# A change to a kernel

A Trainium2 kernel in raw Bass. Each change is traced through the code before it is run; then its result is given, and at the end why.

## The inputs

From the reference program:

~~~python
D_MODEL = 1024
BATCH = 1
SEQ = 1024
DEPTH = 1
DEC_BATCH = 1
DEC_SEQ = 1024
PAST_LEN = 128
MIX_WIDTH = D_MODEL
ATTN_WIDTH = MIX_WIDTH // 2
POOL_WIDTH = MIX_WIDTH - ATTN_WIDTH
HEAD_DIM = 64
N_HEADS = ATTN_WIDTH // HEAD_DIM
N_KV_HEADS = 2
GQA_GROUP = N_HEADS // N_KV_HEADS
KV_WIDTH = N_KV_HEADS * HEAD_DIM
ROT_PAIRS = HEAD_DIM // 4
ROPE_THETA = 10000.0
GRID_W = 64
Q_BLOCK = 128
POOL_WINDOWS = (2, 4, 8, 16)
N_POOL_GROUPS = len(POOL_WINDOWS)
POOL_GROUP_W = POOL_WIDTH // N_POOL_GROUPS
IN_WIDTH = ATTN_WIDTH + 2 * KV_WIDTH + POOL_WIDTH
N_EXPERTS = 16
CAPACITY_FACTOR = 2
D_FF = 2048
LN_EPS = 1e-5
RMS_EPS = 1e-6
ALPHA = (2.0 * DEPTH) ** 0.25
BETA = (8.0 * DEPTH) ** -0.25
kernel_name = "hybrid_attn_pool_ec_moe_encoder"
_drawn_inputs = setup_inputs
def setup_inputs(seed: int = 0) -> dict:
    key = jax.random.key(seed)
    ks = jax.random.split(key, 20)
    f32 = jnp.float32
    nrm = lambda k, shape, s: jax.random.normal(k, shape, f32) * s
    return {
        "x_prompt": jax.random.normal(ks[0], (BATCH, SEQ, D_MODEL), f32),
        "x_sample": jax.random.normal(ks[1], (DEC_BATCH, DEC_SEQ, D_MODEL), f32),
        "ln_in_g": 1.0 + nrm(ks[2], (D_MODEL,), 0.02),
        "ln_in_b": nrm(ks[3], (D_MODEL,), 0.02),
        "w_in": nrm(ks[4], (DEPTH, D_MODEL, IN_WIDTH), D_MODEL ** -0.5),
        "q_norm_g": 1.0 + nrm(ks[5], (DEPTH, HEAD_DIM), 0.02),
        "k_norm_g": 1.0 + nrm(ks[6], (DEPTH, HEAD_DIM), 0.02),
        "w_pool": nrm(ks[7], (DEPTH, N_POOL_GROUPS, POOL_GROUP_W, POOL_GROUP_W), POOL_GROUP_W ** -0.5),
        "pool_scale": 1.0 + nrm(ks[8], (DEPTH, POOL_WIDTH), 0.02),
        "w_out": nrm(ks[9], (DEPTH, MIX_WIDTH, D_MODEL), BETA * MIX_WIDTH ** -0.5),
        "ln1_g": 1.0 + nrm(ks[10], (DEPTH, D_MODEL), 0.02),
        "ln1_b": nrm(ks[11], (DEPTH, D_MODEL), 0.02),
        "w_router": nrm(ks[12], (DEPTH, D_MODEL, N_EXPERTS), D_MODEL ** -0.5),
        "w_gate": nrm(ks[13], (DEPTH, N_EXPERTS, D_MODEL, D_FF), D_MODEL ** -0.5),
        "w_up": nrm(ks[14], (DEPTH, N_EXPERTS, D_MODEL, D_FF), D_MODEL ** -0.5),
        "w_down": nrm(ks[15], (DEPTH, N_EXPERTS, D_FF, D_MODEL), BETA * D_FF ** -0.5),
        "ln2_g": 1.0 + nrm(ks[16], (DEPTH, D_MODEL), 0.02),
        "ln2_b": nrm(ks[17], (DEPTH, D_MODEL), 0.02),
    }
def setup_inputs(seed=0):
    import zlib
    import numpy as np
    out = dict(_drawn_inputs(seed))
    spreads = {}
    factors = {'ln_in_b': 2.867,
     'q_norm_g': 8.0,
     'k_norm_g': 8.0,
     'pool_scale': 7.677,
     'ln1_g': 2.688,
     'ln1_b': 2.755,
     'ln2_g': 2.855,
     'ln2_b': 2.874}
    for name, (base, spread) in spreads.items():
        noise = np.random.default_rng([zlib.crc32(name.encode()), seed]).standard_normal(out[name].shape)
        drawn = base * np.exp(spread * noise) if base else spread * noise
        out[name] = __import__('jax').numpy.asarray(drawn.astype(out[name].dtype))
    for name, factor in factors.items():
        out[name] = (out[name] * factor).astype(out[name].dtype)
    return out
~~~

## The kernel

This version passes the check below. Parts that the changes do not touch are left out, as marked.

~~~python
import numpy as np
from contextlib import ExitStack
import concourse.bass as bass
from concourse import mybir
def encoder_layer(nc, x, ln_in_g, ln_in_b, w_in, qk_gain, w_pool, pool_scale, w_out, ln1_g, ln1_b, w_router,
                  w_gate, w_up, w_down, ln2_g, ln2_b, rope_cos, rope_sin, pool_edge, eye, flip, out):
    f32, f32r, u32 = mybir.dt.float32, mybir.dt.float32r, mybir.dt.uint32
    ALU, ACT, AX = mybir.AluOpType, mybir.ActivationFunctionType, mybir.AxisListType
    P = 128
    TOK, D = x.shape
    GROUPS = 2
    SEQ = TOK // GROUPS
    KD = D // P
# ... lines 14 to 21 left out
    E, _, F = w_gate.shape
# ... lines 23 to 25 left out
    TILES = TOK // P
# ... lines 27 to 38 left out
    with ctx:
        def sem(name):
            return ctx.enter_context(nc.semaphore(name))
        def alloc(stack):
            return lambda name, shape, dt=f32: stack.enter_context(nc.sbuf_tensor(name, shape, dt))
        def palloc(stack):
            return lambda name, shape, dt=f32: stack.enter_context(nc.psum_tensor(name, shape, dt))
# ... lines 46 to 52 left out
        sb = alloc(ctx)
        ident = sb("ident", [P, P])
        gain_b = sb("gain_b", [P, 2, D])
        eps = sb("eps", [P, 2])
        alpha = sb("alpha", [P, 1])
        logits = sb("logits", [P, TILES, E])
        mv = sb("mv", [P, 2, 2])
# ... lines 60 to 65 stand in the diff
        q_raw = early[:, 0:GT * QC].rearrange("p (t c) -> p t c", c=QC)
        k_raw = early[:, GT * QC:GT * (QC + HD)].rearrange("p (t c) -> p t c", c=HD)
        v_raw = early[:, GT * (QC + HD):GT * (QC + 2 * HD)].rearrange("p (t c) -> p t c", c=HD)
        wo_raw = early[:, 0:W_RING * D].rearrange("p (k c) -> p k c", c=D)
        ident_r = sb("ident_r", [P, P], f32r)
        sa = ExitStack()
        sb, pb = alloc(sa), palloc(sa)
        PAIRS = TILES // 2
        win_h = sb("win_h", [P, KD, w_in.shape[1]], f32r)
        win_l = sb("win_l", [P, KD, w_in.shape[1]], f32r)
# ... lines 76 to 100 left out
        sb = alloc(keep)
# ... lines 102 to 107 left out
        sb, pb = alloc(sB), palloc(sB)
# ... lines 109 to 138 left out
        sb, pb = alloc(sc), palloc(sc)
# ... lines 140 to 142 left out
        wr_sb = sb("wr_sb", [P, KD, E])
# ... lines 144 to 146 left out
        hid = sb("hid", [P, 2, D])
        acc = sb("acc", [P, 2, D])
        ht = sb("ht", [P, KD, P])
        ps_o = [pb(f"ps_o{i}", [P, D]) for i in range(2)]
        ps_ht = pb("ps_ht", [P, KD, P])
        ps_l = pb("ps_l", [P, 512])
        sc.close()
        keep.close()
        c_const = sem("c_const")
        WO_SLOTS = W_RING + 3
        WO_EARLY = 3
        wo_slot = [wo_raw[:, i, :] for i in range(W_RING)] + [a[:, 0:D] for a in (upad, win_a, win_b)]
        wo_in = [sem(f"wo_in{i}") for i in range(WO_SLOTS)]
        wo_hi, wo_lo = sem("wo_hi"), sem("wo_lo")
# ... lines 161 to 166 stand in the diff
                                                         sem("l_done"), sem("l_ready"))
        se = ExitStack()
        sb, pb = alloc(se), palloc(se)
        RING = 4
        CHUNK = KD * 2 * P
        w_raw = sb("w_raw", [P, RING, CHUNK])
# ... lines 173 to 177 left out
        x_h = sb("x_h", [P, KD, C2], f32r)
        x_l = sb("x_l", [P, KD, C2], f32r)
        xg = sb("xg", [P, GROUPS, D])
        ysb = sb("ysb", [P, GROUPS, D])
# ... lines 182 to 185 left out
        LN_QUARTER = TILES // 4
        ln_more = sb("ln_more", [P, LN_SLOTS - GROUPS - W_RING, D])
        ln_slot = ([xg[:, k, :] for k in range(GROUPS)] + [early[:, k * D:(k + 1) * D] for k in range(W_RING)]
                   + [ln_more[:, k, :] for k in range(LN_SLOTS - GROUPS - W_RING)])
        fmv = sb("fmv", [P, TILES, 2])
        square = ysb[:, 0, :]
        fsum = sb("fsum", [P, TILES])
        fsq = sb("fsq", [P, TILES])
# ... lines 194 to 206 stand in the diff
        top_f = sb("top_f", [ROWS, CAP])
        flip_sb = sb("flip_sb", [P, P])
        cols_vf = sb("cols_vf", [P, 2, ROWS])
        first_wins = sb("first_wins", [P, GROUPS, E])
        idx_diff = sb("idx_diff", [P, GROUPS, E])
        gate_w8 = sb("gate_w8", [P, GROUPS * E])
        idx_t = sb("idx_t", [P, GROUPS * E], u32)
        idx_g = sb("idx_g", [P, GROUPS], u32)
# ... lines 215 to 218 left out
        ps_y = [pb(f"ps_y{i}", [P, D]) for i in range(GROUPS)]
        ps_x = pb("ps_x", [P, 4, P])
        se.close()
        w_dma = [sem(f"w_dma{i}") for i in range(RING)]
        w_hi, w_lo = sem("w_hi"), sem("w_lo")
        cols_ready = sem("cols_ready")
        d_step, d_exp, d_aff = sem("d_step"), sem("d_exp"), sem("d_aff")
        top_ready, flip_in = sem("top_ready"), sem("flip_in")
        x_in_g = [sem(f"x_in_g{g}") for g in range(GROUPS)]
        xt_d, x_hi, x_lo = sem("xt_d"), sem("x_hi"), sem("x_lo")
# ... lines 229 to 247 left out
        XR = GROUPS * KD // 4
# ... lines 249 to 277 left out
        def stage_end(eng, n):
            eng.drain().then_inc(stage_over, 1)
# ... lines 280 to 290 left out
        def after_step(t, start):
            pv = t // 2 - 1 if t % 2 == 0 else None
            add = (t - 3) // 2 if t % 2 == 1 else None
# ... lines 294 to 297 left out
        def turns_of(last):
            found = []
            for t in range(NSTEP + (3 if last else 0)):
                found += before_step(t, last)
                _, add, back = after_step(t, False)
# ... lines 303 to 333 left out
        def _(sp):
# ... lines 335 to 354 left out
            def load_k(s, first):
                rows = bass.ds(at(sp, s * SEQ), SEQ)
# ... lines 357 to 359 left out
            def load_v(s, first):
                rows = bass.ds(at(sp, s * SEQ), SEQ)
# ... lines 362 to 364 left out
            def load_q(s, first):
                rows = bass.ds(at(sp, s * SEQ), SEQ)
# ... lines 367 to 369 left out
            def stage_a(b, first, last_b):
# ... lines 371 to 378 left out
                for hf in range(2):
                    j = 2 * b + hf
                    rows = [bass.ds(at(sp, j * (2 * P) + k * P), P)
# ... lines 382 to 432 left out
            def stage_c(b, first, last_b):
                rows = [bass.ds(at(sp, (2 * b + k) * P), P) for k in range(2 if last_b else 4)]
# ... lines 435 to 467 left out
            def stage_e(e, first, last_e):
                ex = bass.ds(e, 1)
                for c in range(NCHUNK):
                    if not (first and c < RING):
                        sp.wait_ge(w_lo, NCHUNK * e + c - RING + 1)
                    if c < NUP:
                        j, kh = divmod(c, 2)
# ... lines 475 to 493 left out
        def _(pe):
# ... lines 495 to 562 left out
            def scores(s, t, kt_at, early, q_number):
# ... lines 564 to 570 left out
                for c in range(SEQ // 512):
                    cols = slice(c * 512, (c + 1) * 512)
# ... lines 573 to 590 left out
            def stage_b(s, first, last_s):
# ... lines 592 to 628 left out
                for t in range(NSTEP + (3 if last_s else 0)):
# ... lines 630 to 638 left out
                    pv, add, bk = after_step(t, first)
# ... lines 640 to 656 left out
            def out_proj(i, sl, c, start, first_tile):
# ... lines 658 to 661 left out
                for k in range(KM):
                    if first_tile and c == 0:
                        pe.wait_ge(wo_lo, k + 1)
                    cols = slice(c * 512, (c + 1) * 512)
# ... lines 666 to 669 left out
            def h_transposes(i, sl, start):
                pe.wait_ge(h_ready, i + 1)
                if not start:
                    pe.wait_ge(ht_ready, i)
                for k in range(KD):
                    last = nc.tensor.transpose(ps_ht[:, k, :], hid[:, sl, k * P:(k + 1) * P], ident[:, :])
                last.then_inc(ht_done, 1)
            def router(i, start):
                pe.wait_ge(ht_ready, i + 1)
                if not start:
                    pe.wait_ge(l_ready, i)
                for k in range(KD):
                    last = nc.tensor.matmul(ps_l[:, 0:E], ht[:, k, :], wr_sb[:, k, :], start=k == 0, stop=k == KD - 1)
                last.then_inc(l_done, 1)
            def stage_c(b, first):
                for sl in range(2):
                    i = 2 * b + sl
                    out_proj(i, sl, 0, first, first and sl == 0)
                    if not first:
                        router(i - 2, first)
                    out_proj(i, sl, 1, first, first and sl == 0)
                    if not (first and sl == 0):
                        h_transposes(i - 1, 1 - sl, first)
            stage_c(0, True)
            pe.wait_ge(c_const, 48)
            for sl in range(2):
                out_proj(2 + sl, sl, 0, False, False)
                router(sl, sl == 0)
                out_proj(2 + sl, sl, 1, False, False)
                h_transposes(1 + sl, 1 - sl, False)
# ... lines 700 to 712 stand in the diff
            pe.wait_ge(flip_in, 16)
            pe.wait_ge(cols_ready, 1)
            nc.tensor.matmul(ps_x[:, 1, 0:2 * ROWS], flip_sb[:, :], cols_vf[:, :, :].rearrange("p c r -> p (c r)"),
                             start=True, stop=True).then_inc(d_step, 1)
            pe.wait_ge(top_ready, 2)
            def x_round(e, n, start):
                g, r = divmod(n, KD // 4)
                pe.wait_ge(x_in_g[g], 16 * (e + 1))
                if not start:
                    pe.wait_ge(x_lo, XR * e + n)
# ... lines 723 to 725 left out
                for c in range(4):
                    k = 4 * r + c
                    last = nc.tensor.transpose(dst[:, c, :], xg[:, g, k * P:(k + 1) * P], ident[:, :])
                last.then_inc(xt_d, 1)
            for n in range(XR):
                x_round(0, n, True)
            def gate_up(e, j, kh, first):
                c = 2 * j + kh
                pe.wait_ge(w_lo, NCHUNK * e + c + 1)
                wh = w_h[:, c % RING, :].rearrange("p (k f) -> p k f", k=KC)
                wl = w_l[:, c % RING, :].rearrange("p (k f) -> p k f", k=KC)
# ... lines 737 to 742 stand in the diff
                    for kk in range(KC):
                        k = kh * KC + kk
                        for q, (a, w) in enumerate(((x_h, wh), (x_h, wl), (x_l, wh))):
                            last = nc.tensor.matmul(out_gu, a[:, k, tok], w[:, kk, :],
                                                    start=k == 0 and q == 0, stop=k == KD - 1 and q == 2)
                    if kh == 1:
                        last.then_inc(gu_done, 1)
                if kh == 0:
                    last.then_inc(gu_done, 1)
            def hidden_transposes(e, j):
                pe.wait_ge(hf_ready, GROUPS * (FBLK * e + j) + 2)
                if j:
                    pe.wait_ge(h_split, FBLK * e + j)
                for sub in range(2):
                    for g in range(GROUPS):
                        last = nc.tensor.transpose(ps_x[:, GROUPS * sub + g, :], hf[:, j % 2, g, sub * P:(sub + 1) * P],
# ... lines 759 to 765 stand in the diff
                        hidden_transposes(e, j - 1)
                    gate_up(e, j, 1, first)
                for m in range(KF // 2):
                    c = NUP + m
                    pe.wait_ge(w_lo, NCHUNK * e + c + 1)
                    pe.wait_ge(h_split, FBLK * e + m + 1)
# ... lines 772 to 774 left out
                    for kk, g in (((0, 0), (1, 0), (0, 1), (1, 1)) if own else ((0, 0), (0, 1), (1, 0), (1, 1))):
                        k = 2 * m + kk
                        tok = slice(g * CAP, (g + 1) * CAP)
                        for q, (a, w) in enumerate(((hh, w_h), (hh, w_l), (hl, w_h))):
                            for c2 in range(D // 512):
# ... lines 780 to 793 left out
        def _(act):
            act.wait_ge(eps_set, 1)
            def ln_in_sd(j):
                for tt in range(2):
                    act.wait_ge(var_ready, 2 * j + tt + 1)
                    nc.scalar.activation(sd[:, tt, :], mv[:, tt, 1:2], ACT.Sqrt, bias=eps[:, 0:1]).then_inc(sd_ready, 1)
            def xt_hi_copy(j, hf, free):
                for tt in range(2):
# ... lines 802 to 804 left out
                    nc.scalar.activation(xt_h[:, hf, :, tt * P:(tt + 1) * P], ps_xt[tt][:, :, :], ACT.Copy).then_inc(xt_hi, 1)
            def squares(j, tt, start):
# ... lines 807 to 815 left out
                nc.scalar.activation(qkv[:, tt, :, KVC - HD:KVC],
                                     ps_kv[:, KVW:2 * KVW].rearrange("p (v c) -> p v c", c=HD), ACT.Copy).then_inc(v_ready, 1)
                act.wait_ge(ss_ready, i + 1)
                nc.scalar.activation(rn[:, tt, 0:HEADS + KVH], ss[:, tt, 0:HEADS + KVH], ACT.Sqrt,
                                     bias=eps[:, 1:2], scale=1.0 / HD).then_inc(rms_sd, 1)
            def u_copy(j, hf, cp, free, b):
# ... lines 822 to 824 left out
                nc.scalar.activation(ust[:, hf, 2 * cp:2 * cp + 2, :], ps_u[cp][:, :, :], ACT.Copy).then_inc(u_ready, 1)
# ... lines 826 to 841 left out
            def win_hi_copy(k):
                act.wait_ge(win_in[k % RAW], 16 * (k // RAW + 1))
                nc.scalar.activation(win_h[:, k, :], win_raw[k % RAW], ACT.Copy).then_inc(win_hi, 1)
# ... lines 845 to 881 left out
            def wo_hi_copy(k):
                act.wait_ge(wo_in[k % WO_SLOTS], 16 * (k // WO_SLOTS + 1))
                nc.scalar.activation(wo_h[:, k, :], wo_slot[k % WO_SLOTS], ACT.Copy).then_inc(wo_hi, 1)
            k_hi_copy()
            for lo in range(2):
                act.wait_ge(kt_full, lo + 1)
                nc.scalar.activation((kt_h, kt_l)[lo][:, 0:SEQ], ps_s[lo][:, :], ACT.Copy).then_inc(kt_free, 1)
# ... lines 889 to 893 left out
            def stage_b(s, first, last_s):
                def hi(t):
                    b = t // 2
                    for r in range(2):
# ... lines 898 to 900 left out
                        nc.scalar.activation(pt_h[:, b % 2, 4 * r:4 * r + 4, (t % 2) * P:(t % 2 + 1) * P],
                                             ps_t[r][:, :, :], ACT.Copy).then_inc(pt_hi, 1)
# ... lines 903 to 906 left out
                for t in range(NSTEP + (3 if last_s else 0)):
# ... lines 908 to 915 left out
                    pv, add, bk = after_step(t, first)
# ... lines 917 to 919 left out
                    if pv is not None:
                        act.wait_ge(pv_done, NQB * s + pv + 1)
                        nc.scalar.activation(o_hl[:, pv % 2, :], ps_pv[:, 0:QB], ACT.Copy).then_inc(o_ready, 1)
                        if pv == -1:
                            v_hi_copy(s, False)
                    if bk is not None:
# ... lines 926 to 928 left out
                        nc.scalar.activation(mix[:, bass.ds((col if bk >= 0 else col_before) + off, QB)],
                                             ps_m[:, 0:2, :].rearrange("p c t -> p (c t)"), ACT.Copy).then_inc(m_free, 1)
            steps(act, SLOTS, stage_b)
            def mix_hi(i, sl, start):
                if not start:
                    act.wait_ge(o_done, 2 * i - 2)
                cols = bass.ds(at(act, i * P), P)
                nc.scalar.activation(mx_h[:, sl, 0:NW, :], mix_at.rearrange("p v j t -> p (v j) t")[:, :, cols], ACT.Copy)
                nc.scalar.activation(mx_h[:, sl, NW:KM, :], mix_pl[:, :, cols], ACT.Copy).then_inc(mx_hi, 1)
            act.wait_ge(b_const, 80)
            wo_after = {0: (3,), 2: (4, 5), 4: (6, 7)}
            for n in range(0, GROUPS * NW, 2):
                g, w = divmod(n, NW)
                if g == 1 and w == 2:
                    act.wait_ge(pl_dve, NW // 2)
                    act.drain()
# ... lines 945 to 951 left out
            def logit_copy(i):
                act.wait_ge(l_done, i + 1)
                nc.scalar.activation(logits[:, bass.ds(i, 1), :], ps_l[:, 0:E].unsqueeze(1), ACT.Copy).then_inc(l_ready, 1)
            def ht_copy(i, start):
                act.wait_ge(ht_done, i + 1)
                if not start:
                    act.wait_ge(l_done, i)
                nc.scalar.activation(ht[:, :, :], ps_ht[:, :, :], ACT.Copy).then_inc(ht_ready, 1)
            def stage_c(b, first, last_b):
                for sl in range(2):
                    i = 2 * b + sl
                    if not (last_b and sl == 1):
                        mix_hi(i + 1, 1 - sl, first and sl == 0)
                    if not first:
                        logit_copy(i - 2)
                    if not (first and sl == 0):
                        ht_copy(i - 1, first)
                    act.wait_ge(c_var, i + 1)
# ... lines 970 to 985 stand in the diff
                g, r = divmod(n, KD // 4)
                act.wait_ge(xt_d, XR * e + n + 1)
                nc.scalar.activation(x_h[:, 4 * r:4 * r + 4, g * CAP:(g + 1) * CAP], x_bank(n, start), ACT.Copy).then_inc(x_hi, 1)
            for n in range(XR):
                x_hi_copy(0, n, True)
            def stage_e(e, first, last_e):
                def hidden_hi(j):
# ... lines 993 to 995 left out
                    nc.scalar.activation(hh[:, 2 * j:2 * j + 2, :].rearrange("p k t -> p (k t)"),
                                         ps_x[:, :, :].rearrange("p c t -> p (c t)"), ACT.Copy).then_inc(h_hi, 1)
                def ln_sums(*tiles):
# ... lines 999 to 1002 left out
                def ln_means(q):
                    quarter = slice(LN_QUARTER * q, LN_QUARTER * (q + 1))
                    act.drain()
                    nc.scalar.activation(fminus[:, quarter, 0], fsum[:, quarter], ACT.Copy, scale=-1.0 / D)
                    act.drain()
                def ln_squares(*tiles):
                    for i in tiles:
                        act.drain()
                        nc.scalar.activation(square[:, :], ln_slot[i % LN_SLOTS], ACT.Square,
                                             bias=fminus[:, i, :], accum_out=fsq[:, i:i + 1])
                def ln_roots(q):
                    quarter = slice(LN_QUARTER * q, LN_QUARTER * (q + 1))
                    if q in LN_BY_ACT:
                        act.drain()
                        nc.scalar.activation(fsd[:, quarter, 0], fsq[:, quarter], ACT.Sqrt, bias=eps[:, 0:1],
                                             scale=1.0 / D).then_inc(f_sd, 1)
                    else:
                        act.wait_ge(f_var, 4 if q == 0 else 8)
                        nc.scalar.activation(fminus[:, quarter, :], fmv[:, quarter, 0:1], ACT.Copy, scale=-1.0)
                        nc.scalar.activation(fsd[:, quarter, :], fmv[:, quarter, 1:2], ACT.Sqrt, bias=eps[:, 0:1]).then_inc(f_sd, 1)
                        act.drain()
# ... lines 1024 to 1060 left out
                if not last_e:
                    act.wait_ge(dn_done, (KF // 2) * (e + 1))
                    for g in range(GROUPS):
                        if not first:
                            act.wait_ge(scat[g], 16 * e)
                        nc.scalar.activation(ysb[:, g, :], ps_y[g][:, :], ACT.Identity,
                                             scale=gate_w8[:, bass.ds(e + g * GOFF, 1)]).then_inc(y_ready, 1)
            steps(act, E, stage_e)
            for g in range(GROUPS):
                act.wait_ge(own_var, g + 1)
                nc.scalar.activation(sd[:, g, :], mv[:, g, 1:2], ACT.Sqrt, bias=eps[:, 0:1]).then_inc(own_sd, 1)
        @block.vector
        def _(dve):
# ... lines 1074 to 1155 left out
            def wo_lo_sub(k):
                dve.wait_ge(wo_hi, k + 1)
                nc.vector.tensor_tensor(wo_l[:, k, :], wo_slot[k % WO_SLOTS], wo_h[:, k, :].bitcast(f32),
                                        ALU.subtract).then_inc(wo_lo, 1)
# ... lines 1160 to 1163 left out
            def stage_b(s, first, last_s):
                def lo(t):
                    b = t // 2
                    for r in range(2):
                        dve.wait_ge(pt_hi, 2 * (NSTEP * s + t) + r + 1)
                        cols = slice((t % 2) * P, (t % 2 + 1) * P)
                        nc.vector.tensor_tensor(pt_l[:, b % 2, 4 * r:4 * r + 4, cols], ps_t[r][:, :, :],
                                                pt_h[:, b % 2, 4 * r:4 * r + 4, cols].bitcast(f32), ALU.subtract).then_inc(pt_lo, 1)
                for t in range(NSTEP + (3 if last_s else 0)):
# ... lines 1173 to 1183 left out
                    _, add, _ = after_step(t, first)
                    if add is not None:
# ... lines 1186 to 1188 left out
                        dve.drain()
                        dve.wait_ge(m_full, turn_no(s, last_s, ("add", add)) + 1)
                        nc.vector.tensor_tensor(at_tok[:, i:i + 2, (h % 2) * HD:(h % 2 + 1) * HD], ps_m[:, 0:2, 0:HD],
                                                rinv[:, j:j + 2].unsqueeze(2).to_broadcast([P, 2, HD]),
                                                ALU.mult).then_inc(m_free, 1)
            steps(dve, SLOTS, stage_b)
            def mix_lo(i, sl):
                cols = bass.ds(at(dve, i * P), P)
# ... lines 1197 to 1199 left out
                nc.vector.tensor_tensor(mx_l[:, sl, NW:KM, :], mix_pl[:, :, cols],
                                        mx_h[:, sl, NW:KM, :].bitcast(f32), ALU.subtract).then_inc(mx_lo, 1)
            def pool_scale_up(n):
                g, w = divmod(n, NW)
                dve.wait_ge(pm_done, n + 1)
                nc.vector.tensor_scalar(mix_pl[:, w, g * SEQ:(g + 1) * SEQ], ps_s[n % 2][:, :], psc[:, w:w + 1], None,
                                        ALU.mult).then_inc(pl_dve, 1)
# ... lines 1207 to 1219 left out
            def stage_c(b, first, last_b):
                for sl in range(2):
# ... lines 1222 to 1225 left out
                    if not first:
                        dve.wait_ge(h_st[sl], 16 * b)
                        dve.wait_ge(ht_done, i - 1)
                        dve.wait_ge(acc_ready, i - 1)
                    for c in range(2):
                        cols = slice(c * 512, (c + 1) * 512)
                        dve.wait_ge(o_done, 2 * i + c + 1)
                        nc.vector.scalar_tensor_tensor(hid[:, sl, cols], res[:, sl, cols], ALPHA, ps_o[sl][:, cols],
                                                       ALU.mult, ALU.add).then_inc(r_ready, 1)
                        dve.wait_ge(r_ready, 2 * i + c + 1)
                        nc.vector.bn_stats(bst[:, sl, c, :], hid[:, sl, cols])
                    dve.drain()
# ... lines 1238 to 1277 stand in the diff
            nc.vector.tensor_copy(cols_vf[:, :, :], ps_x[:, 0, 0:2 * ROWS].rearrange("p (c r) -> p c r", c=2)).then_inc(cols_ready, 1)
            dve.wait_ge(d_step, 3)
            a_val, a_at = (cols_vf[:, c, :].rearrange("p (g h e) -> p g h e", g=GROUPS, h=2)[:, :, 0, :] for c in range(2))
            b_val, b_at = (ps_x[:, 1, c * ROWS:(c + 1) * ROWS].rearrange("p (g h e) -> p g h e", g=GROUPS, h=2)[:, :, 1, :]
                           for c in range(2))
            nc.vector.tensor_tensor(first_wins[:, :, :], a_val, b_val, ALU.is_ge)
            nc.vector.tensor_tensor(gate_w8.rearrange("p (g e) -> p g e", g=GROUPS), a_val, b_val, ALU.max)
            nc.vector.scalar_tensor_tensor(idx_diff[:, :, :], a_at, float(HALF), b_at, ALU.subtract, ALU.subtract)
            dve.drain()
            nc.vector.tensor_tensor(idx_diff[:, :, :], idx_diff[:, :, :], first_wins[:, :, :], ALU.mult)
            dve.drain()
            for g in range(GROUPS):
                last = nc.vector.scalar_tensor_tensor(idx_t[:, g * E:(g + 1) * E], b_at[:, g, :], float(g * SEQ + HALF),
                                                      idx_diff[:, g, :], ALU.add, ALU.add)
            last.then_inc(top_ready, 1)
            def x_lo_sub(e, n, start):
                g, r = divmod(n, KD // 4)
                dve.wait_ge(x_hi, XR * e + n + 1)
                dst = (slice(None), slice(4 * r, 4 * r + 4), slice(g * CAP, (g + 1) * CAP))
                nc.vector.tensor_tensor(x_l[dst], x_bank(n, start), x_h[dst].bitcast(f32), ALU.subtract).then_inc(x_lo, 1)
            for n in range(XR):
                x_lo_sub(0, n, True)
            def stage_e(e, first, last_e):
                def hidden_lo(j):
                    dve.wait_ge(h_hi, FBLK * e + j + 1)
                    nc.vector.tensor_tensor(hl[:, 2 * j:2 * j + 2, :].rearrange("p k t -> p (k t)"),
                                            ps_x[:, :, :].rearrange("p c t -> p (c t)"),
                                            hh[:, 2 * j:2 * j + 2, :].rearrange("p k t -> p (k t)").bitcast(f32),
                                            ALU.subtract).then_inc(h_split, 1)
                def ln_stats(*tiles):
                    for i in tiles:
# ... lines 1309 to 1311 left out
                        dve.drain()
                        nc.vector.bn_aggr(fmv[:, i, :], bst[:, i % 2, :, :]).then_inc(f_var, 1)
                def ln_scale(*tiles):
                    for i in tiles:
                        slot = ln_slot[i % LN_SLOTS]
                        if i % LN_QUARTER == 0:
                            dve.wait_ge(f_sd, i // LN_QUARTER + 1)
                            nc.vector.reciprocal(frs[:, i:i + LN_QUARTER, :], fsd[:, i:i + LN_QUARTER, :])
                            dve.drain()
                        dve.wait_ge(f_centred, i + 1)
                        nc.vector.scalar_tensor_tensor(slot, slot, frs[:, i, :], gain_b[:, 0, :], ALU.mult, ALU.mult)
                        dve.drain()
                        nc.vector.tensor_tensor(slot, slot, gain_b[:, 1, :], ALU.add).then_inc(f_ready, 1)
                for j in range(FBLK):
# ... lines 1326 to 1328 left out
                    for g in range(GROUPS):
# ... lines 1330 to 1333 left out
                        nc.vector.tensor_tensor(hf[:, j % 2, g, :], sg[:, g, :], ps_gu[n % 3][:, 1, :],
                                                ALU.mult).then_inc(hf_ready, 1)
# ... lines 1336 to 1355 left out
            for g in range(GROUPS):
                dve.wait_ge(own_in[g], 16)
                dve.wait_ge(own_done[g], 1)
                for c in range(2):
                    cols = slice(c * 512, (c + 1) * 512)
                    gate = gate_w8[:, g * GOFF + E - 1:g * GOFF + E]
                    nc.vector.scalar_tensor_tensor(ysb[:, g, cols], ps_y[g][:, cols], gate, ysb[:, g, cols],
                                                   ALU.mult, ALU.add).then_inc(own_sum, 1)
# ... lines 1364 to 1376 left out
        def _(pool):
            pool.wait_ge(rope_in, 48)
            def stage_a(b, first, last_b):
                for hf in range(2):
                    j = 2 * b + hf
                    start = first and hf == 0
                    for tt in range(2):
# ... lines 1384 to 1398 left out
                        pool.drain()
# ... lines 1400 to 1409 left out
            def split_q(n):
# ... lines 1411 to 1417 left out
                pool.drain()
                nc.gpsimd.tensor_tensor(q_hl[:, n % 2, :, HD:P], q, q_hl[:, n % 2, :, 0:HD].bitcast(f32),
                                        ALU.subtract).then_inc(q_split, 1)
            def split_k(s):
# ... lines 1422 to 1428 left out
                pool.drain()
                for d in range(2):
                    nc.gpsimd.tensor_tensor(kd_l[:, :, d * HD:(d + 1) * HD], k_raw[:, :, :],
                                            kd_h[:, :, d * HD:(d + 1) * HD].bitcast(f32), ALU.subtract).then_inc(k_split, 1)
            def pool_window(n):
# ... lines 1434 to 1436 left out
                pool.dma_start(upad[:, PAD:PAD + SEQ], ut_d[w, :, g * SEQ:(g + 1) * SEQ]).then_inc(u_in, 16)
                pool.wait_ge(u_in, 16 * n + 16)
                src, n_in, width = upad, SEQ + 2 * PAD, 1
                for k in range(w + 1):
# ... lines 1441 to 1443 left out
                    pool.drain()
# ... lines 1445 to 1449 left out
                pool.drain()
                nc.gpsimd.tensor_scalar(win, win, 1.0 / width, None, ALU.mult)
                pool.drain()
                nc.gpsimd.tensor_tensor(mix_pl[:, w, g * SEQ:(g + 1) * SEQ], win, upad[:, PAD:PAD + SEQ],
                                        ALU.subtract).then_inc(m_ready, 1)
# ... lines 1455 to 1467 left out
            def stage_c(b, first, last_b):
                for sl in range(2):
                    i = 2 * b + sl
                    pool.wait_ge(h_ready, i + 1)
                    if not first:
                        pool.wait_ge(acc_st[sl], 16 * b)
                    nc.gpsimd.tensor_tensor(acc[:, sl, :], hid[:, sl, :], alpha[:, 0:1].to_broadcast([P, D]),
                                            ALU.mult).then_inc(acc_ready, 1)
            steps(pool, TILES // 2, stage_c)
            stage_end(pool, 3)
            nc.gpsimd.memset(no_shift[:, :], 0)
            for c in range(RING):
                pool.wait_ge(w_hi, c + 1)
                nc.gpsimd.tensor_tensor(w_l[:, c, :], w_raw[:, c, :], w_h[:, c, :].bitcast(f32), ALU.subtract).then_inc(w_lo, 1)
            pool.wait_ge(top_ready, 2)
# ... lines 1483 to 1494 stand in the diff
                    nc.gpsimd.tensor_copy(idx_e[:, g:g + 1], idx_t[:, bass.ds(e + g * GOFF, 1)])
                pool.drain()
                pool.wait_ge(y_ready, GROUPS * (e + 1))
                nc.gpsimd.tensor_tensor(idx_s[:, :], idx_e[:, :], no_shift[:, :], ALU.add)
                pool.drain()
                for g in range(GROUPS):
                    pool.indirect_dma_start(out=acc_d[:, :], in_=ysb[:, g, :], in_offset=None,
                                            out_offset=bass.IndirectOffsetOnAxis(ap=idx_s[:, g:g + 1], axis=0),
                                            compute_op=ALU.add).then_inc(scat[g], 16)
# ... lines 1504 to 1514 left out
            pool.drain()
            pool.wait_ge(f_sd, max(LN_BY_ACT) + 1)
            for g in range(GROUPS):
                pool.indirect_dma_start(out=ysb[:, g, :], out_offset=None, in_=acc_d[:, :],
                                        in_offset=bass.IndirectOffsetOnAxis(ap=idx_g[:, g:g + 1], axis=0)
                                        ).then_inc(own_in[g], 16)
            nc.gpsimd.tensor_tensor(idx_s[:, :], idx_e[:, :], no_shift[:, :], ALU.add)
            pool.drain()
            for k in range(LN_SLOTS):
                pool.wait_ge(y_st[k], 16 * TILES // LN_SLOTS)
# ... lines 1525 to 1531 left out
def lay_out(x_prompt, x_sample, ln_in_g, ln_in_b, w_in, q_norm_g, k_norm_g, w_pool, pool_scale, w_out,
# ... lines 1533 to 1535 left out
    rows = lambda v: np.ascontiguousarray(np.broadcast_to(v, (128, v.shape[-1])))
# ... lines 1537 to 1574 left out
~~~

## The check

Each version is built for the chip and then run in the instruction-level simulator with its race detector on. The run must end, and the outputs must be finite and agree with the reference within bounds. A version can fail by a data race, a semaphore race, a deadlock, NaN or inf, wrong values, a read of memory that it has not written, or a refusal by the build. The simulator fills memory that was never written with NaN and refuses most reads of bytes that still belong to an earlier tile.

## Change 1, to the kernel above

~~~diff
--- before.py
+++ after.py
@@ -60,6 +60,13 @@
         bst = sb("bst", [P, 2, 2, 6])
         sd = sb("sd", [P, 2, 1])
         rs = sb("rs", [P, 2, 1])
+        HALF = SEQ // 2
+        HT = HALF // P
+        ROWS = GROUPS * 2 * E
+        soft = sb("soft", [P, HT, ROWS])
+        lmax = sb("lmax", [P, TILES])
+        lsum = sb("lsum", [P, TILES])
+        exp_first = sb("exp_first", [P, 1])
         QC = AW // KVH
         W_RING = 3
         early = sb("early", [P, max(GT * (QC + 2 * HD), W_RING * D)])
@@ -161,6 +168,7 @@
         res_in = [sem(f"res_in{i}") for i in range(2)]
         mx_hi, mx_lo, o_done = sem("mx_hi"), sem("mx_lo"), sem("o_done")
         r_ready, c_var, c_sd, h_ready = sem("r_ready"), sem("c_var"), sem("c_sd"), sem("h_ready")
+        h_half, ht_half, ht_half_ready = sem("h_half"), sem("ht_half"), sem("ht_half_ready")
         h_st = [sem(f"h_st{i}") for i in range(2)]
         acc_st = [sem(f"acc_st{i}") for i in range(2)]
         acc_ready, ht_done, ht_ready, l_done, l_ready = (sem("acc_ready"), sem("ht_done"), sem("ht_ready"),
@@ -194,13 +202,7 @@
         fsd = sb("fsd", [P, TILES, 1])
         frs = sb("frs", [P, TILES, 1])
         fminus = sb("fminus", [P, TILES, 1])
-        lmax = sb("lmax", [P, TILES])
-        lsum = sb("lsum", [P, TILES])
-        HALF = SEQ // 2
         GOFF = E
-        HT = HALF // P
-        ROWS = GROUPS * 2 * E
-        soft = sb("soft", [P, HT, ROWS])
         aff = sb("aff", [ROWS, HALF])
         top_v = sb("top_v", [ROWS, CAP])
         top_i = sb("top_i", [ROWS, CAP], u32)
@@ -700,13 +702,31 @@
             with pe.Fori(2, TILES // 2) as b:
                 stage_c(b, False)
             router(TILES - 2, False)
-            h_transposes(TILES - 1, 1, False)
-            router(TILES - 1, False)
+            pe.wait_ge(h_half, 1)
+            pe.wait_ge(ht_ready, TILES - 1)
+            for k in range(KD // 2):
+                last = nc.tensor.transpose(ps_ht[:, k, :], hid[:, 1, k * P:(k + 1) * P], ident[:, :])
+            last.then_inc(ht_half, 1)
+            pe.wait_ge(h_ready, TILES)
+            for k in range(KD // 2, KD):
+                last = nc.tensor.transpose(ps_ht[:, k, :], hid[:, 1, k * P:(k + 1) * P], ident[:, :])
+            last.then_inc(ht_done, 1)
+            pe.wait_ge(l_ready, TILES - 1)
+            for k in range(KD):
+                if k == 0:
+                    pe.wait_ge(ht_half_ready, 1)
+                if k == KD // 2:
+                    pe.wait_ge(ht_ready, TILES)
+                last = nc.tensor.matmul(ps_l[:, 0:E], ht[:, k, :], wr_sb[:, k, :], start=k == 0, stop=k == KD - 1)
+            last.then_inc(l_done, 1)
+            for t in range(HT):
+                if t == 0:
+                    pe.wait_ge(d_aff, 1)
+                if t == HT - 1:
+                    pe.wait_ge(d_aff, 2)
+                last = nc.tensor.transpose(ps_x[0:ROWS, t, :], soft[:, t, :], ident[:, :])
+            last.then_inc(d_step, 1)
             stage_end(pe, 3)
-            pe.wait_ge(d_aff, 1)
-            for t in range(HT):
-                last = nc.tensor.transpose(ps_y[0][0:ROWS, t * P:(t + 1) * P], soft[:, t, :], ident[:, :])
-            last.then_inc(d_step, 1)
             pe.wait_ge(top_ready, 1)
             nc.tensor.transpose(ps_x[:, 0, 0:ROWS], top_v[:, :], ident[0:ROWS, 0:ROWS])
             nc.tensor.transpose(ps_x[:, 0, ROWS:2 * ROWS], top_f[:, :], ident[0:ROWS, 0:ROWS]).then_inc(d_step, 1)
@@ -737,6 +757,8 @@
                 for g in range(GROUPS):
                     n = GROUPS * j + g
                     tok = slice(g * CAP, (g + 1) * CAP)
+                    if first and j == 0:
+                        pe.wait_ge(x_lo, (KD // 4) * g + kh + 1)
                     if kh == 0 and not (first and n < 3):
                         pe.wait_ge(hf_ready, GROUPS * FBLK * e + n - 2)
                     out_gu = ps_gu[n % 3][:, :, :].rearrange("p u f -> p (u f)")
@@ -759,7 +781,8 @@
                                                    ident[:, :])
                 last.then_inc(hx_done, 1)
             def stage_e(e, first, last_e):
-                pe.wait_ge(x_lo, XR * (e + 1))
+                if not first:
+                    pe.wait_ge(x_lo, XR * (e + 1))
                 for j in range(FBLK):
                     gate_up(e, j, 0, first)
                     if j:
@@ -970,16 +993,23 @@
                     nc.scalar.activation(sd[:, sl, :], mv[:, sl, 1:2], ACT.Sqrt, bias=eps[:, 0:1]).then_inc(c_sd, 1)
             steps(act, TILES // 2, stage_c)
             logit_copy(TILES - 2)
-            ht_copy(TILES - 1, False)
+            nc.scalar.activation(exp_first[:, :], eps[:, 0:1], ACT.Exp)
+            act.wait_ge(l_done, TILES - 1)
+            act.wait_ge(ht_half, 1)
+            nc.scalar.activation(ht[:, 0:KD // 2, :], ps_ht[:, 0:KD // 2, :], ACT.Copy).then_inc(ht_half_ready, 1)
+            act.wait_ge(ht_done, TILES)
+            nc.scalar.activation(ht[:, KD // 2:KD, :], ps_ht[:, KD // 2:KD, :], ACT.Copy).then_inc(ht_ready, 1)
+            act.wait_ge(d_exp, 1)
+            nc.scalar.activation(logits[:, 0:TILES - 1, :], logits[:, 0:TILES - 1, :], ACT.Exp).then_inc(d_exp, 1)
             logit_copy(TILES - 1)
+            act.wait_ge(d_exp, 3)
+            nc.scalar.activation(logits[:, TILES - 1:TILES, :], logits[:, TILES - 1:TILES, :], ACT.Exp).then_inc(d_exp, 1)
             stage_end(act, 3)
             def w_hi_copy(e, c, start):
                 act.wait_ge(w_dma[c % RING], landed(e, c))
                 if not start:
                     act.wait_ge(*(used(e, c - RING) if c >= RING else used(e - 1, NCHUNK + c - RING)))
                 nc.scalar.activation(w_h[:, c % RING, :], w_raw[:, c % RING, :], ACT.Copy).then_inc(w_hi, 1)
-            act.wait_ge(d_exp, 1)
-            nc.scalar.activation(logits[:, :, :], logits[:, :, :], ACT.Exp).then_inc(d_exp, 1)
             for c in range(RING):
                 w_hi_copy(0, c, True)
             def x_hi_copy(e, n, start):
@@ -1238,40 +1268,57 @@
                     nc.vector.bn_aggr(mv[:, sl, :], bst[:, sl, :, :]).then_inc(c_var, 1)
                     dve.wait_ge(c_sd, i + 1)
                     nc.vector.reciprocal(rs[:, sl, :], sd[:, sl, :])
-                    nc.vector.scalar_tensor_tensor(hid[:, sl, :], hid[:, sl, :], mv[:, sl, 0:1], gain_b[:, 0, :],
-                                                   ALU.subtract, ALU.mult)
-                    dve.drain()
-                    nc.vector.scalar_tensor_tensor(hid[:, sl, :], hid[:, sl, :], rs[:, sl, :], gain_b[:, 1, :],
-                                                   ALU.mult, ALU.add).then_inc(h_ready, 1)
+                    parts = 2 if last_b and sl == 1 else 1
+                    for c in range(parts):
+                        cols = slice(c * D // parts, (c + 1) * D // parts)
+                        nc.vector.scalar_tensor_tensor(hid[:, sl, cols], hid[:, sl, cols], mv[:, sl, 0:1], gain_b[:, 0, cols],
+                                                       ALU.subtract, ALU.mult)
+                        dve.drain()
+                        last = nc.vector.scalar_tensor_tensor(hid[:, sl, cols], hid[:, sl, cols], rs[:, sl, :],
+                                                              gain_b[:, 1, cols], ALU.mult, ALU.add)
+                        last.then_inc(h_ready if c == parts - 1 else h_half, 1)
             steps(dve, TILES // 2, stage_c)
+            def softmax_of(tiles, already):
+                n = tiles.stop - tiles.start
+                nc.vector.reduce_max(lmax[:, tiles], logits[:, tiles, :], axis=AX.X)
+                dve.drain()
+                nc.vector.tensor_tensor(logits[:, tiles, :], logits[:, tiles, :],
+                                        lmax[:, tiles].unsqueeze(2).to_broadcast([P, n, E]), ALU.subtract).then_inc(d_exp, 1)
+                dve.wait_ge(d_exp, already + 2)
+                nc.vector.reduce_sum(lsum[:, tiles], logits[:, tiles, :], axis=AX.X)
+                dve.drain()
+                nc.vector.reciprocal(lsum[:, tiles], lsum[:, tiles])
+                dve.drain()
+            by_half = lambda a: a.rearrange("p (q t) e -> p q t e", t=HT)
+            affinity = soft.rearrange("p t (q e) -> p q t e", e=E)
+            shares = by_half(logits[:, :, :])
+            over = by_half(lsum[:, :].unsqueeze(2).to_broadcast([P, TILES, E]))
+            QUARTERS = TILES // HT
+            dve.wait_ge(l_ready, TILES - 1)
+            softmax_of(slice(0, TILES - 1), 0)
+            nc.vector.tensor_tensor(affinity[:, :, 0:HT - 1, :], shares[:, :, 0:HT - 1, :], over[:, :, 0:HT - 1, :],
+                                    ALU.mult).then_inc(d_aff, 1)
+            nc.vector.tensor_tensor(affinity[:, 0:QUARTERS - 1, HT - 1, :], shares[:, 0:QUARTERS - 1, HT - 1, :],
+                                    over[:, 0:QUARTERS - 1, HT - 1, :], ALU.mult)
+            dve.wait_ge(l_ready, TILES)
+            softmax_of(slice(TILES - 1, TILES), 2)
+            nc.vector.tensor_tensor(affinity[:, QUARTERS - 1, HT - 1, :], shares[:, QUARTERS - 1, HT - 1, :],
+                                    over[:, QUARTERS - 1, HT - 1, :], ALU.mult).then_inc(d_aff, 1)
             stage_end(dve, 3)
-            nc.vector.reduce_max(lmax[:, :], logits[:, :, :], axis=AX.X)
-            dve.drain()
-            nc.vector.tensor_tensor(logits[:, :, :], logits[:, :, :], lmax[:, :].unsqueeze(2).to_broadcast([P, TILES, E]),
-                                    ALU.subtract).then_inc(d_exp, 1)
-            dve.wait_ge(d_exp, 2)
-            nc.vector.reduce_sum(lsum[:, :], logits[:, :, :], axis=AX.X)
-            dve.drain()
-            nc.vector.reciprocal(lsum[:, :], lsum[:, :])
-            dve.drain()
-            by_half = lambda a: a.rearrange("p (q t) e -> p q t e", t=HT)
-            nc.vector.tensor_tensor(soft.rearrange("p t (q e) -> p q t e", e=E), by_half(logits[:, :, :]),
-                                    by_half(lsum[:, :].unsqueeze(2).to_broadcast([P, TILES, E])),
-                                    ALU.mult).then_inc(d_aff, 1)
             dve.wait_ge(d_step, 1)
-            nc.vector.tensor_copy(aff[:, :], ps_y[0][0:ROWS, 0:HALF])
             def w_lo_sub(e, c):
                 dve.wait_ge(w_hi, NCHUNK * e + c + 1)
                 nc.vector.tensor_tensor(w_l[:, c % RING, :], w_raw[:, c % RING, :], w_h[:, c % RING, :].bitcast(f32),
                                         ALU.subtract).then_inc(w_lo, 1)
             for r in range(CAP // 8):
                 cols = slice(8 * r, 8 * r + 8)
+                left = aff[:, :] if r else ps_x[0:ROWS, :, :].rearrange("p c t -> p (c t)")
                 dve.drain()
-                nc.vector.max(top_v[:, cols], aff[:, :])
+                nc.vector.max(top_v[:, cols], left)
                 dve.drain()
-                nc.vector.max_index(top_i[:, cols], top_v[:, cols], aff[:, :])
+                nc.vector.max_index(top_i[:, cols], top_v[:, cols], left)
                 if r < CAP // 8 - 1:
-                    nc.vector.match_replace(aff[:, :], top_v[:, cols], aff[:, :], -1.0)
+                    nc.vector.match_replace(aff[:, :], top_v[:, cols], left, -1.0)
             dve.drain()
             nc.vector.tensor_copy(top_f[:, :], top_i[:, :]).then_inc(top_ready, 1)
             dve.wait_ge(d_step, 2)
@@ -1483,12 +1530,13 @@
             def gather(e, start):
                 if not start:
                     pool.wait_ge(xt_d, XR * e)
+                    for g in range(GROUPS):
+                        nc.gpsimd.tensor_copy(idx_g[:, g:g + 1], idx_t[:, bass.ds(e + g * GOFF, 1)])
+                    pool.drain()
                 for g in range(GROUPS):
-                    nc.gpsimd.tensor_copy(idx_g[:, g:g + 1], idx_t[:, bass.ds(e + g * GOFF, 1)])
-                pool.drain()
-                for g in range(GROUPS):
+                    rows = idx_t[:, g * GOFF:g * GOFF + 1] if start else idx_g[:, g:g + 1]
                     pool.indirect_dma_start(out=xg[:, g, :], out_offset=None, in_=h_d[:, :],
-                                            in_offset=bass.IndirectOffsetOnAxis(ap=idx_g[:, g:g + 1], axis=0)
+                                            in_offset=bass.IndirectOffsetOnAxis(ap=rows, axis=0)
                                             ).then_inc(x_in_g[g], 16)
             def scatter(e):
                 for g in range(GROUPS):
~~~

### Trace

1. The hunks in order.
- Persistent allocations: `soft`, `lmax`, `lsum` move up, `exp_first` is new; HALF, HT, ROWS move with them.
- Three semaphores are new: `h_half`, `ht_half`, `ht_half_ready`.
- The stage E copies of those allocations go.
- PE tail of stage C: tile 15's transposes and router are split in halves; the affinity transposes go to `ps_x`, before `stage_end(pe, 3)`.
- `gate_up`: piecewise `x_lo` waits for the first expert at j == 0; `stage_e` keeps the whole wait otherwise.
- ACT tail: a dummy Exp, split `ht` copies, two Exps on `logits`.
- DVE: the last `hid` is normalised in two halves; softmax runs as tiles 0..14, then 15; the first top-8 round reads `ps_x`.
- Pool: the first gather indexes by `idx_t` directly.

2. Constants: TOK 2048, D 1024, KD 8, TILES 16, E 16, HALF 512, HT 4, ROWS 64, XR 4. `soft` is 4*64*4 = 1024 B per partition, `lmax` and `lsum` 64 B each, `exp_first` 4 B. Totals cannot be formed with allocations left out. All names the new block needs (SEQ, P, GROUPS, E, TILES) are set earlier, and `sb` is still `alloc(ctx)` there.

3. Does `ps_x` overlap stage C's PSUM while stage C is live? Stage C: `ps_o` 2 x 4 KiB (banks 0-3), `ps_ht` 4 KiB (4-5), `ps_l` 2 KiB (6). Stage E: `ps_gu`, in three tiles indexed `n % 3`, must precede `ps_y`, as `se.close()` follows `ps_x`. Its tile is u=2 by f=256 fp32, one bank: banks 0-2, `ps_y` 3-6, `ps_x` 7. That is eight banks in all. The printed stage C tiles leave bank 7 alone; `ps_y[0]`, the former target, would have overlapped `ps_o` and `ps_ht`. Lines 140-142 and 144-146 are left out, but stage C's PE code names no other PSUM tensor. The move is coherent.

4. DVE halves, i = 15. `parts` is 2 only for `last_b and sl == 1`; SP uses `last_b` in a Python conditional range, so it is a Python value. c = 0: subtract-multiply on columns 0:512, drain, multiply-add, `h_half` = 1. c = 1: columns 512:1024, then `h_ready` = 16. `rs` is written before the first drain, and is read after it. Other tiles take one part, columns 0:1024, and increment `h_ready` as before. Pool's `h_ready` i + 1 count is intact.

5. PE tail. `h_half` 1 covers columns 0:512, which transposes k = 0..3 read. `ht_ready` 15 says ACT has read tile 14 out of `ps_ht`. k = 0..3 fill 4*128*4 = 2048 B, exactly bank 4; k = 4..7 fill bank 5. ACT's read of the first half and PE's write of the second thus use different banks. The Trainium skill's PSUM page says different banks run clean. Is `ht` overwritten while router(14) reads it? ACT waits `l_done` 15 first. The last router waits `l_ready` 15 for `ps_l`, `ht_half_ready` 1 at k = 0 and `ht_ready` 16 at k = 4. Counts: fifteen `ht_copy` calls plus one make 16.

6. `d_exp`, with two writers. DVE subtracts tiles 0..14: 1. ACT waits 1, Exp: 2. DVE waits `already + 2` = 2. DVE subtracts tile 15: 3. ACT waits 3, Exp: 4. DVE waits 4. Each increment follows a wait on the other's, so no value has two possible makers. `d_aff` (1, 2) is DVE only; `d_step` is PE only.

7. Deadlock check. ACT waits `d_exp` 1 before `logit_copy(15)`. DVE supplies it after `l_ready` 15, which `logit_copy(14)` gives earlier on ACT. DVE then waits `l_ready` 16; ACT gives it after `l_done` 16 from PE, which needs `ht_ready` 16, an earlier ACT instruction. PE's `d_aff` 2 comes from DVE before DVE's `stage_end`. There is no cycle.

8. Softmax slices. The first multiply covers t = 0..2 of all quarters (tiles 0-2, 4-6, 8-10, 12-14); the second covers tiles 3, 7, 11; the third tile 15. All sixteen are covered, and no share is used before its sum: `softmax_of` ends with a drain. While those run, ACT writes only logits tile 15. PE after `d_aff` 1 reads `soft[:, 0:3, :]`, elements 0..191, while DVE writes elements from 192. PE reads t = 3 after `d_aff` 2; the second multiply has long been drained by then. Shapes match: [P,4,3,16], [P,3,16], [P,16], with at most three free dimensions.

9. `exp_first` reads `eps`, which ACT waited for at its start, and nobody reads the result. Copies between the Exps are safe: the Trainium skill's ScalarE page says copy stands in every table set.

10. The top-8 loop, r = 0: `left` is `ps_x[0:64]`, 512 fp32, after `d_step` 1. `max` has one PSUM input; `max_index` and `match_replace` each have `top_v` in SBUF and one PSUM input, which VectorE may read. `aff` is first written whole by r = 0's `match_replace`, then r = 1 drains and reads it. r = 15 replaces nothing. So `aff` has no unwritten read. PE overwrites `ps_x` only after `top_ready` 1, behind all r = 0 reads on DVE.

11. `gate_up` in the first expert: kh = 0 reads k = 0..3, which is round r = 0. Waits: g0 kh0 at 1, g1 kh0 at 3, g0 kh1 at 2, g1 kh1 at 4. Round n = 2g + r adds `x_lo` n + 1, so each wait covers its slice of `x_h` and `x_l`. j = 1 follows the wait for 4, as does the first `hidden_transposes` into `ps_x`.

12. Can `gate_up` write a bank that `x_bank(n, True)` still holds? The definition is left out. If the rounds use `ps_y`, the four banks are disjoint from `ps_gu`. With `ps_gu[n]` for round n, waits 1 and 3 release banks 0 and 1 in time. A shifted mapping onto `ps_gu`, for one, could collide; nothing printed shows one. This remains the least settled place.

13. First gather: pool waits `top_ready` 2, set by the second `idx_t` write; the first is earlier on the same in-order engine. Columns 0 and 16 are [P,1] uint32, the same shape as `idx_g[:, g:g + 1]`. `idx_g` is written by every later gather, and the final own gather has the last expert's rows. Nothing rewrites `idx_t` while the DMA reads.

14. Weighing: no printed fault. The riskiest accesses are the early write of bank 7 in stage C, closed by the bank count of step 3, and `gate_up` beginning before all x rounds are split, closed for SBUF by the waits of step 11 and for PSUM only as far as step 12 goes. Space growth is small but its total is unseen. The forecast is a pass, with a PSUM race as the leading alternative.

Verdict before the run: it passes the check (chance of passing: 87 in 100).

### Result

The version failed with a semaphore race.

~~~text
SemaphoreRace: DVE (I-12483) increments semaphore 135:w_lo from 4 to 5 and is not ordered after SP (I-466)'s wait for it >= 2, which can be met by Pool (I-13554) (incremented it to 2) and also by this update: on hardware the wait may pass after either.
~~~

## Trying a fix

The message sets DVE's `w_lo` 4 to 5 against SP's wait for 2, the one for chunk 5, c - RING + 1 = 2. Pool makes 1 to 4 in its RING loop; DVE makes 5 in `w_lo_sub(0, 4)`. DVE reaches it after its x rounds, hence after `x_in_g`, hence after Pool issued the first gather. Before the change `pool.drain()` held that gather until Pool's four subtractions had completed. Change 1 put the drain under `if not start`, so issuing the gather no longer proves them complete. `gate_up(0, 0, 0)` proves only 1, by its own `w_lo` wait. The repair must order 5 after Pool's increments; a drain before both forms of the gather does so for every early `w_lo` wait, while the direct `idx_t` index stays.

~~~diff
--- before.py
+++ after.py
@@ -1533,5 +1533,5 @@
                     for g in range(GROUPS):
                         nc.gpsimd.tensor_copy(idx_g[:, g:g + 1], idx_t[:, bass.ds(e + g * GOFF, 1)])
-                    pool.drain()
+                pool.drain()
                 for g in range(GROUPS):
                     rows = idx_t[:, g * GOFF:g * GOFF + 1] if start else idx_g[:, g:g + 1]
~~~

The chain closes: Pool's four `w_lo` increments, drain, gather, `x_in_g`, PE's transposes, ACT's `x_hi`, DVE's x rounds, then `w_lo` 5. An increment ordered after the counted ones cannot race with SP's or PE's waits for 1 to 4. Later gathers keep their drain after the copies. No count or allocation changes, and the drain waits only on earlier Pool work. The left-out `x_bank` mapping and late stage E remain the main risk. Chance of passing: 90 in 100.

The patched version passed the check.

The run confirms that one dedented `pool.drain()` ends the race and that no second fault shows; it was not on a chip. The patch cures the fault: the increments are ordered, not the check quieted. It gives up the start gather's freedom from that drain, while the direct `idx_t` index stays. The calls of `gather` and `w_lo_sub` stand in left-out lines. Each can only follow its definition: `gather` is defined after Pool's RING loop, and every DVE line from `w_lo_sub`'s definition through the x rounds is printed without a call, so DVE's fifth increment comes after them. The try's "must order 5 after Pool's increments" is too strict: ordering 5 after the waits for the lower counts would serve as well. No other printed place needs mending.

## Why change 1 failed

An increment that a wait does not count is safe when it is ordered after the wait, or after the increments that the wait did count. DVE's fifth increment was ordered after neither. The GPSIMD page of the Trainium skill adds that an instruction's completion gates only what waits on its semaphore.

Were DVE's increment to arrive first, SP could overwrite `w_raw` slot 1 while Pool reads it. Whether a chip's timing allows that is not run and unclear.

The trace in hindsight. Step 13 holds in what it states, "First gather: pool waits `top_ready` 2", but it stopped short. It tested the new index operand and never asked what else the removed `pool.drain()` ordered; step 1 had already reduced that hunk to "the first gather indexes by `idx_t` directly". No step visited `w_lo`.

The printed code showed where to look. Before the definition of `gather` stand four Pool subtractions incrementing `w_lo`; DVE's `w_lo_sub` increments the same semaphore, and SP waits on it at low counts. Waiting for `top_ready` orders DVE before Pool, not Pool's own earlier work before the gather.

Step 14's "no printed fault" was false, and its leading alternative, a PSUM race, was not what the run reported. The counts in steps 6 and 11 hold, but they concern `d_exp` and `x_lo`.

To carry over. When a change drops a drain whose evident reason has gone, list every increment still pending on that engine, and for a semaphore that a second engine also increments, check that the second's update is still ordered after the first engine's counted increments, or else after each wait that it could help to meet.
